# A change to a kernel

A Trainium2 kernel in Tile. Each change is traced through the code before it is run; then its result is given, and at the end why.

## The inputs

From the reference program:

~~~python
D_MODEL = 1024
BATCH = 1
SEQ = 256
DEPTH = 1
ATT_HEADS = 8
HEAD_DIM = 64
ATT_WIDTH = ATT_HEADS * HEAD_DIM
MOBA_BLOCK = 256
MOBA_TOPK = 3
Q_CHUNK = 64
ATT_SCALE = 1.0 / math.sqrt(HEAD_DIM)
SSM_WIDTH = D_MODEL // 2
SSM_GROUP = 16
SSM_GROUPS = SSM_WIDTH // SSM_GROUP
SSM_STATE = 64
DT_MIN = 1e-3
DT_MAX = 1e-1
D_FF = 2816
N_ADA = 9
EPS = 1e-6
NEG = -1e30
IN_SPLITS = [ATT_WIDTH, 2 * ATT_WIDTH, 3 * ATT_WIDTH, 3 * ATT_WIDTH + SSM_WIDTH,
             3 * ATT_WIDTH + SSM_WIDTH + D_MODEL]
IN_COLS = 3 * ATT_WIDTH + SSM_WIDTH + 2 * D_MODEL
kernel_name = "hybrid_moba_s5_macaron_adaln"
_first_inputs = setup_inputs
_narrow_inputs = setup_inputs
~~~

The reference program's inputs, by name, type and shape:

~~~text
x: float32 [1, 256, 1024]
c: float32 [1, 1024]
w_ada: float32 [1, 1024, 9216]
b_ada: float32 [1, 9216]
norm_ffn1: float32 [1, 1024]
w_ffn1_in: float32 [1, 1024, 5632]
w_ffn1_out: float32 [1, 2816, 1024]
norm_mix: float32 [1, 1024]
w_in: float32 [1, 1024, 4096]
lam_re: float32 [1, 32, 64]
lam_im: float32 [1, 32, 64]
log_dt: float32 [1, 32]
ssm_b_re: float32 [1, 32, 64, 16]
ssm_b_im: float32 [1, 32, 64, 16]
ssm_c_re: float32 [1, 32, 16, 64]
ssm_c_im: float32 [1, 32, 16, 64]
ssm_d: float32 [1, 512]
w_glu: float32 [1, 512, 512]
b_glu: float32 [1, 512]
w_br_att: float32 [1, 512, 1024]
w_br_ssm: float32 [1, 512, 1024]
w_out: float32 [1, 1024, 1024]
norm_ffn2: float32 [1, 1024]
w_ffn2_in: float32 [1, 1024, 5632]
w_ffn2_out: float32 [1, 2816, 1024]
norm_final: float32 [1024]
~~~

## The kernel

This version passes the check below. Parts that the changes do not touch are left out, as marked.

~~~python
import math
from collections import deque
from contextlib import ExitStack
import concourse.bass as bass
import concourse.tile as tile
from concourse import mybir
from concourse._compat import with_exitstack
from concourse.masks import make_identity
F32 = mybir.dt.float32
F32R = mybir.dt.float32r
I32 = mybir.dt.int32
AF = mybir.ActivationFunctionType
ALU = mybir.AluOpType
S = 256
D = 1024
FF = 2816
KD = D // 128
NPAIR = FF // 256
HEADS = 8
SCALE = 0.125
EPS = 1e-6
MAGIC = 12582912.0
NC4 = S // 4
NRAW = 4
LATE = 6
NSPLIT = 5
AHEAD = 4
FILL_DELAY = 4
PUMP = 1
MIX_ADA = (0, 0, 1, 1, 1, 1, 1, 1, 1, 1, 1, 1, 1, 1)
HOLD = 3
RAWS = 2
KTILES = 7
WARM = (10, 0, 2, 2, 4)
HOOKS = ((3, 6, 7, 9), (6, 9, 10, 11))
ORDERED = 2
E_ = mybir.EngineType
MAN = None
STREAMED = ("h_hi", "h_lo", "big0", "big1", "ssm_L", "ssm_Pr", "ssm_Pi")
FILL = (
# ... lines 41 to 46 left out
PADW = 32
WN = 128
@with_exitstack
def kernel_body(ctx, tc, T, out):
    nc = tc.nc
    parts = {}
    def part(name):
        parts[name] = ctx.enter_context(tc.tile_pool(name=name, bufs=1))
        return parts[name]
    part("const")
    place = {}
    for i in range(5):
        for t in (STREAMED if i == 0 else ()) + (f"a{i}",):
            place[t] = f"str{i}"
        for t in FILL[i] if i < 4 else ():
            place[t] = f"fill{i}"
    part("str0").tile([128, PAD0 // 4], F32, name="pad0")
# ... lines 64 to 68 left out
    part("wts").tile([128, PADW // 4], F32, name="padw")
    place.update(w_hi="wts", w_lo="wts")
    pool = part("pool")
    class Const:
        def tile(self, shape, dt, name):
            return parts[place.get(name, "const")].tile(shape, dt, name=name)
    const = Const()
    psum = ctx.enter_context(tc.tile_pool(name="psum", bufs=1, space=bass.MemoryType.PSUM))
    def bank(i):
        return psum.tile([128, 512], F32, tag=f"bank{i}", name=f"bank{i}")
    def sb(tag, shape, dt=F32, bufs=1, name=None):
        return parts[place.get(tag, "pool")].tile(shape, dt, tag=tag, name=name or tag, bufs=bufs)
    x, w_ada, w_in = T["x"], T["w_ada"][0], T["w_in"][0]
    NFF = FF // 128
    raw_items = []
    quanta = []
    def add_unit(view, srcs, halves):
        raw_items.append(("w", view, srcs))
        for f in halves:
            quanta.append((len(raw_items) - 1, f))
    def in_unit(w, c0):
        add_unit(
            [KD, 256], [(slice(None), w[:, c0:c0 + 256].rearrange("(k p) c -> p k c", p=128))],
            [lambda r: r[:, :, 0:128], lambda r: r[:, :, 128:256]],
        )
    def two_unit(w, c0, c1):
        add_unit(
            [KD, 256],
            [(slice(128 * i, 128 * i + 128), w[:, c:c + 128].rearrange("(k p) c -> p k c", p=128))
             for i, c in enumerate((c0, c1))],
            [lambda r: r[:, :, 0:128], lambda r: r[:, :, 128:256]],
        )
    def row_unit(w, k0):
        add_unit(
            [2, D], [(slice(None), w[k0 * 128:(k0 + 2) * 128, :].rearrange("(k p) c -> p k c", p=128))],
            [lambda r: r[:, 0:1, :], lambda r: r[:, 1:2, :]],
        )
    def ada_unit(v, j):
        raw_items.append(("a", [2, D], [(
            slice(None),
            w_ada[j * 256:(j + 1) * 256, v * D:(v + 1) * D].rearrange("(k p) c -> p k c", p=128),
        )], v, j))
    def ada_block(b):
        raw_items.append(("b", [KD, 256], [
            (slice(128 * n, 128 * n + 128),
             w_ada[:, v * D + b * 128:v * D + (b + 1) * 128].rearrange("(k p) c -> p k c", p=128))
            for n, v in enumerate((1, 0))
        ]))
    def ffn_plan(first):
        if first:
            pairs = [(first,)] + [(j, j + 1) for j in range(first + 1, NFF, 2)]
            outs = [2, 2, 4] + [2] * (len(pairs) - 3)
        else:
            pairs = [(j, j + 1) for j in range(0, NFF, 2)]
            outs = [0] + [2] * (len(pairs) - 1)
        plan, o = [], 0
        for p, n in zip(pairs, outs):
            plan.append(("in", p))
            for _ in range(min(n, NFF - HOLD - o)):
                plan.append(("out", o))
                o += 1
# ... lines 130 to 133 left out
    def ffn_units(w_gu, w_down, first, spread):
# ... lines 135 to 144 left out
        for kind, a in ffn_plan(first) + [("out", o) for o in range(NFF - HOLD, NFF)]:
            if kind == "in":
                if len(a) == 2:
                    units.append(lambda a=a: in_unit(w_gu, a[0] * 128))
                    units.append(lambda a=a: in_unit(w_gu, FF + a[0] * 128))
                else:
                    units.append(lambda a=a: two_unit(w_gu, a[0] * 128, FF + a[0] * 128))
            elif a % 2 == 0:
                units.append(lambda a=a: row_unit(w_down, a))
        total, put, room = len(spread), 0, len(units) - 5
        for n, u in enumerate(units):
            u()
            while put < total and put * room < total * (n + 1):
                ada_unit(*spread.popleft())
                put += 1
    ffn_units(T["w_ffn1_in"][0], T["w_ffn1_out"][0], KTILES, [(v, j) for v in (2, 4, 3) for j in range(4)])
    mix_ada = deque((v, j) for v in (5, 7, 6) for j in range(4))
    def mix_sprinkle(n=1):
        for _ in range(n):
            if mix_ada:
                ada_unit(*mix_ada.popleft())
    def quarter_units(w, n):
        for j in range(n):
            add_unit(
                [4, 512], [(slice(None), w[:, j * 512:(j + 1) * 512].rearrange("(k p) c -> p k c", p=128))],
                [lambda r: r[:, :, 0:256], lambda r: r[:, :, 256:512]],
            )
    def v_units():
        for j in range(2):
            add_unit(
                [4, 512], [(slice(None), w_in[j * 512:(j + 1) * 512, 1024:1536].rearrange("(k p) c -> p k c", p=128))],
                [lambda r: r[:, 0:2, :], lambda r: r[:, 2:4, :]],
            )
# ... lines 178 to 198 left out
    held = {}
    def load():
        while state["loaded"] < len(raw_items):
# ... lines 202 to 204 left out
            ring = held.setdefault(own, [])
            size = 4 if own else NRAW
            if len(ring) >= size and ring[-size] not in done:
                break
            ring.append(i)
            if own:
                slot, src = item[1] % 4, item[2]
                fc = src.shape[2]
                if slot < 2:
                    r = [sb(f"a{1 + 2 * slot + n}", [128, 1, fc]) for n in range(2)]
                    for n in range(2):
                        nc.sync.dma_start(out=r[n], in_=src[:, n:n + 1, :])
                else:
                    g = sb(f"ssm_G{slot - 2}", [128, 2, fc])
                    nc.sync.dma_start(out=g, in_=src)
                    r = [g[:, n:n + 1, :] for n in range(2)]
            else:
                a, b = item[1]
                r = sb("raw", [128, 2048], bufs=NRAW)[:, 0:a * b].rearrange("p (a b) -> p a b", a=a)
# ... lines 224 to 227 left out
    def consume_ada(i):
# ... lines 229 to 233 left out
        for k in range(2):
            cs = csil[:, 2 * j + k, 0:1]
            if j == 0 and k == 0:
                nc.vector.tensor_scalar(a, r[:, k, :], cs, None, op0=ALU.mult)
            else:
                nc.vector.scalar_tensor_tensor(out=a, in0=r[:, k, :], scalar=cs, in1=a, op0=ALU.mult, op1=ALU.add)
        if j == 3:
            ada_done(v)
    def finish(i):
        done.add(i)
        load()
    def run_ada(i):
        while i < len(raw_items) and raw_items[i][0] == "a" and i not in done:
            consume_ada(i)
            finish(i)
            i += 1
    def split_hi(k):
        i, view = quanta[k]
        r = view(raw_tiles[i])
        a, b = r.shape[1:]
        hi = sb("w_hi", [128, 1024], F32R, bufs=NSPLIT)[:, 0:a * b].rearrange("p (a b) -> p a b", a=a)
        nc.scalar.copy(hi, r)
        state["split"] += 1
        return k, r, hi
    def split_lo(k, r, hi):
        i = quanta[k][0]
        a, b = r.shape[1:]
        lo = sb("w_lo", [128, 1024], F32R, bufs=NSPLIT)[:, 0:a * b].rearrange("p (a b) -> p a b", a=a)
        nc.vector.tensor_tensor(out=lo, in0=r, in1=hi.bitcast(F32), op=ALU.subtract)
        split_tiles[k] = (hi, lo)
        if k + 1 == len(quanta) or quanta[k + 1][0] != i:
            raw_tiles.pop(i)
            finish(i)
            run_ada(i + 1)
    def ensure_split(q):
        while state["split"] <= min(q, len(quanta) - 1) and quanta[state["split"]][0] in raw_tiles:
            split_lo(*split_hi(state["split"]))
    def fill(force=False):
        if pe_fill and (force or pe_fill[0][0] <= state["q"]):
            pe_fill.popleft()[1]()
    def nextq(ahead=AHEAD):
        q = state["q"]
        state["q"] += 1
        ensure_split(q + ahead)
        assert q in split_tiles
        return split_tiles.pop(q)
    def mm3(o, st, mv, first, last):
        nc.tensor.matmul(o, st[0], mv[0], start=first, stop=False)
        nc.tensor.matmul(o, st[0], mv[1], start=False, stop=False)
        nc.tensor.matmul(o, st[1], mv[0], start=False, stop=last)
    rows = [const.tile([n, 128], F32, name=f"rows{i}") for i, n in enumerate((8, 80, 56))]
# ... lines 285 to 291 left out
    def small_loads():
        r0 = 0
        for nm in ("lam_re", "lam_im"):
            nc.gpsimd.dma_start(out=rows[2][r0:r0 + 16, :], in_=T[nm][0].rearrange("(i g) p -> i (g p)", g=2))
            r0 += 16
        for nm, n in (("norm_mix", 8), ("norm_ffn2", 8), ("ssm_d", 4), ("b_glu", 4)):
            nc.gpsimd.dma_start(out=rows[2][r0:r0 + n, :], in_=T[nm].rearrange("o (k p) -> (o k) p", p=128))
            r0 += n
        nc.gpsimd.dma_start(out=ldt2, in_=T["log_dt"].rearrange("o (i g) -> (o g) i", g=2))
    ones = const.tile([128, 128], F32, name="ones")
    nc.vector.memset(ones, 1.0)
    one1 = ones[:, 0:1]
    mhalf = const.tile([128, 2], F32, name="mhalf")
    nc.vector.memset(mhalf, -0.5)
    ident = const.tile([128, 128], F32, name="ident")
    make_identity(nc, ident)
    csil = const.tile([128, KD, 32], F32, name="csil")
    nc.gpsimd.memset(csil, 0.0)
    xT = const.tile([128, KD, S], F32, name="xT")
    ldt2 = const.tile([2, 16], F32, name="ldt2")
    sel = const.tile([2, 2, 64], F32, name="sel")
    cols0 = const.tile([128, 80], F32, name="cols0")
    cols = const.tile([128, 56], F32, name="cols")
    bada = cols0[:, 0:72].rearrange("p (v k) -> p v k", k=KD)
    ldt = const.tile([128, 16], F32, name="ldt")
    norm_cols = {1: cols0[:, 72:80], 4: cols[:, 32:40], 7: cols[:, 40:48]}
    hbglu = const.tile([128, 4], F32, name="hbglu")
    dq = const.tile([128, 16], F32, name="dq")
    lam_r, lam_i = cols[:, 0:16], cols[:, 16:32]
    def small_inputs():
        p = bank(7)
        nc.tensor.transpose(p[:, 0:56], rows[2], ident[0:56, 0:56])
        nc.tensor.matmul(p[:, 64:80], sel.rearrange("k a b -> k (a b)"), ldt2, start=True, stop=True)
        nc.vector.tensor_copy(cols, p[:, 0:56])
        nc.vector.tensor_copy(ldt, p[:, 64:80])
        nc.vector.tensor_scalar(hbglu, cols[:, 52:56], 0.5, None, op0=ALU.mult)
        dv = dq.rearrange("p (j n) -> p j n", n=4)
        for n in range(4):
            nc.scalar.copy(dv[96:128, :, n], cols[32 * n:32 * n + 32, 48:52])
    ada = {v: const.tile([128, KD], F32, name=f"ada{v}") for v in range(9)}
    def ada_cols(v, p, ks):
        o, b, g = ada[v][:, ks], bada[:, v, ks], norm_cols[v][:, ks] if v in norm_cols else None
        if len(p.shape) == 3:
            o, b, g = (z if z is None else z.rearrange("p (q n) -> p q n", n=2) for z in (o, b, g))
        if v in norm_cols:
            nc.vector.scalar_tensor_tensor(out=o, in0=p, scalar=1.0, in1=b, op0=ALU.add, op1=ALU.add)
            nc.vector.tensor_tensor(out=o, in0=o, in1=g, op=ALU.mult)
        else:
            nc.vector.tensor_tensor(out=o, in0=p, in1=b, op=ALU.add)
            if v % 3 == 2:
                nc.vector.tensor_scalar(o, o, 0.5, None, op0=ALU.mult)
    def spacer():
        p = bank(state["bank"])
        nc.tensor.transpose(p[:, 0:8], rows[0], ident[0:8, 0:8])
    def ada_done(v):
        a = acc.pop(v)
        def sums():
            p = bank(state["bank"])
            for q in range(4):
                nc.tensor.matmul(
                    p[32 * q:32 * q + 32, 0:256], ones[:, 0:32], a[:, q * 256:(q + 1) * 256], start=True, stop=True,
                    tile_position=(0, 32 * q),
                )
            rs = sb("ada_rows", [128, 256])
            nc.scalar.copy(rs, p[:, 0:256])
            pe_fill.appendleft((state["q"] + 1, lambda: turn_rows(rs)))
        def turn_rows(rs):
            p = bank(state["bank"])
            for n in range(2):
                nc.tensor.transpose(p[:, n * 128:n * 128 + 128], rs[:, n * 128:(n + 1) * 128], ident)
            ada_cols(v, p[:, 0:256].rearrange("p (n q c) -> p q n c", n=2, q=4)[:, :, :, 0], slice(0, KD))
            pe_fill.append((state["q"] + 2, spacer))
        pe_fill.append((state["q"] + FILL_DELAY, sums))
# ... lines 365 to 378 left out
    def ada_block_cols(b):
        a = block_sb.pop(b)
        p = bank(7)
        for n in range(2):
            nc.tensor.matmul(p[:, n:n + 1], a[:, n * 128:(n + 1) * 128], one1, start=True, stop=True)
        ks = slice(b, b + 1)
        ada_cols(1, p[:, 0:1], ks)
        ada_cols(0, p[:, 1:2], ks)
    def rstd_of(sums):
        r = sb("rstd", [128, 4], bufs=2)
        nc.vector.tensor_scalar(r[:, 0:2], sums, 1.0 / D, EPS, op0=ALU.mult, op1=ALU.add)
        nc.gpsimd.tensor_tensor(out=r[:, 2:4], in0=r[:, 0:2], in1=mhalf, op=ALU.pow)
        return r[:, 2:4]
    def rstd_rows(r, p):
        dg = sb("diag", [128, S])
        nc.vector.tensor_tensor(
            out=dg.rearrange("p (t c) -> p t c", t=2), in0=ident.unsqueeze(1).to_broadcast([128, 2, 128]),
            in1=r.unsqueeze(2).to_broadcast([128, 2, 128]), op=ALU.mult,
        )
        nc.tensor.matmul(p[:, 0:S], ones, dg, start=True, stop=True)
        return p[:, 0:S]
    def new_h():
        return sb("h_hi", [128, KD, S], F32R), sb("h_lo", [128, KD, S], F32R)
    def make_h(h, l, rb, ks):
        A, B = ada[3 * l + 1], ada[3 * l]
        pend = []
        def low():
            k, t = pend.pop(0)
            nc.vector.scalar_tensor_tensor(
                out=h[1][:, k, :], in0=t, scalar=B[:, k:k + 1], in1=h[0][:, k, :].bitcast(F32),
                op0=ALU.add, op1=ALU.subtract,
            )
# ... lines 411 to 421 left out
    def hk(h, k):
        return h[0][:, k, :], h[1][:, k, :]
    def tile_b(o, w, h, nk, c0=0):
        hi, lo = w
        for k in range(nk):
            mm3(o, (hi[:, k, c0:c0 + 128], lo[:, k, c0:c0 + 128]), hk(h, k), k == 0, k == nk - 1)
    def out_banks():
        bs = [bank(4 + j) for j in range(4)]
        return [bs[j // 2][:, (j % 2) * S:(j % 2) * S + S] for j in range(KD)]
    def proj_mm(ob, w, a, j, first, last):
        mm3_o = ob[j]
        wj = (w[0][:, 0, j * 128:(j + 1) * 128], w[1][:, 0, j * 128:(j + 1) * 128])
        nc.tensor.matmul(mm3_o, wj[0], a[0], start=first and j % 2 == 0, stop=False)
        nc.tensor.matmul(mm3_o, wj[0], a[1], start=False, stop=False)
        nc.tensor.matmul(mm3_o, wj[1], a[0], start=False, stop=last and j % 2 == 1)
    def tail_group(g, ob, ws, acts, gate):
        js = (2 * g, 2 * g + 1)
        for n in range(HOLD):
            for j in js:
                proj_mm(ob, ws[n], acts[n], j, False, n == HOLD - 1)
        def add():
            for j in js:
                nc.vector.scalar_tensor_tensor(
                    out=xT[:, j, :], in0=ob[j], scalar=gate[:, j:j + 1], in1=xT[:, j, :], op0=ALU.mult, op1=ALU.add
                )
        return add
    def add_to(o, a):
        nc.vector.tensor_tensor(out=o, in0=o, in1=a, op=ALU.add)
    def square(g, sq):
        nc.scalar.activation(sq, xT[:, 2 * g:2 * g + 2, :], AF.Square)
    def token_sums(p, parts, first=True, last=True):
        for n, z in enumerate(parts):
            for t in range(2):
                nc.tensor.matmul(
                    p[:, t:t + 1], z[:, t * 128:(t + 1) * 128], one1, start=(first and n == 0 and t == 0),
                    stop=(last and n == len(parts) - 1 and t == 1),
                )
        return p[:, 0:2]
    def proj_tail(ob, ws, acts, gate, each):
        sq = sb("h_lo", [128, KD // 2, 2, S])
        for g in range(KD // 2):
            tail_group(g, ob, ws, acts, gate)()
            each(g)
            square(g, sq[:, g])
            if g == 2:
                add_to(sq[:, 0], sq[:, 1])
                add_to(sq[:, 0], sq[:, 2])
        add_to(sq[:, 0], sq[:, 3])
        return lambda: [sq[:, 0, n, :] for n in range(2)]
    def final_tail(ob, ws, acts, gate, each):
        total, sq = sb("silu", [128, 2, S]), sb("act_f", [128, 2, S])
        for g in range(2):
            tail_group(g, ob, ws, acts, gate)()
            square(g, sq if g else total)
            each(g)
        add_to(total, sq)
        with tc.manual_schedule():
            p = bank(2)
            for g in range(2, 4):
                add = tail_group(g, ob, ws, acts, gate)
                if g == 3:
                    token_sums(p, [total[:, n, :] for n in range(2)], True, False)
                add()
                sq = sb(f"a{g}", [128, 2, S])
# ... lines 486 to 489 left out
                if g == 2:
                    last = sq
            r = rstd_of(token_sums(p, [sq[:, n, :] for n in range(2)], False, True))
            each(2)
            each(3)
        return r
    XW = S + 2
    def raw_rows(l, first_tag):
        A, B = ada[3 * l + 1], ada[3 * l]
# ... lines 499 to 506 left out
        def each(g):
            for n in range(2):
                j = 2 * g + n
                hi, lo = xg[g][:, n, 0, 0:S], xg[g][:, n, 1, 0:S]
                nc.scalar.activation(hi, xT[:, j, :], AF.Copy, scale=A[:, j:j + 1])
                stt(lo, xT[:, j, :], A[:, j:j + 1], hi.bitcast(F32), ALU.mult, ALU.subtract)
        return xg, each
    def raw_pair(xg, bs, ahead=AHEAD, mid=None, late=None):
        w = [nextq(ahead)]
        if mid:
            mid()
        w.append(nextq(ahead))
        for k in range(KD):
            if late and k == LATE:
                late()
            for (hi, lo), b in zip(w, bs):
                x_hi, x_lo = xg[k // 2][:, k % 2, 0], xg[k // 2][:, k % 2, 1]
                mm3(b[:, 0:XW], (hi[:, k, :], lo[:, k, :]), (x_hi, x_lo), k == 0, k == KD - 1)
    turn = ExitStack()
    def act_tile(g):
        return sb(f"a{g % 5}", [128, 2, 2, S], F32R)
    def ffn_evac(dst, pg, pu, f):
        hi, lo = dst[:, :, 0, :], dst[:, :, 1, :]
        nc.scalar.activation(f, pg, AF.Silu)
        nc.vector.tensor_tensor(out=f, in0=f, in1=pu, op=ALU.mult)
        nc.scalar.copy(hi, f)
        nc.vector.tensor_tensor(out=lo, in0=f, in1=hi.bitcast(F32), op=ALU.subtract)
    def evac_tile(g):
        return sb(("silu", "act_f")[g % 2], [128, 2, S])
    def ffn(h, gate, first, step, each, prepare=None, raw=None, final=False):
        acts = {}
        ng = 0 if first else 4
        raws = 0 if first else 2 * RAWS
        if first:
            pb = [bank(b) for b in range(first)]
            for kb in range(KD):
                order = ExitStack()
                if kb < ORDERED:
                    order.enter_context(tc.manual_schedule(engines=MAN))
                w = [nextq(1), nextq(0)]
                for n in range(2):
                    his, los = (z[:, 0] for z in w[n])
                    passes = ((his, 0), (his, 1), (los, 0))
                    for m in range(first * 3):
                        b, y = (m % first, m // first) if kb < ORDERED else divmod(m, 3)
                        if m % 3 == 0:
                            i = n * first + m // 3
# ... lines 554 to 558 left out
                        nc.tensor.matmul(
                            pb[b][:, n * S:(n + 1) * S], z[:, b * 128:(b + 1) * 128], h[hl][:, kb, :],
                            start=(kb == 0 and n == 0 and y == 0), stop=(kb == KD - 1 and n == 1 and y == 2),
                        )
                order.close()
            for b in range(first):
                if b % 2 == 0:
                    at, ev = act_tile(ng), evac_tile(ng)
                    ng += 1
                d = at[:, b % 2:b % 2 + 1]
                p3 = pb[b].rearrange("p (a b) -> p a b", a=2)
                ffn_evac(d, p3[:, 0:1, :], p3[:, 1:2, :], ev[:, b % 2:b % 2 + 1, :])
                acts[b] = (d[:, 0, 0, :], d[:, 0, 1, :])
        ob = None
        for kind, a in ffn_plan(first):
            if kind == "in":
                if a[0] < raws:
                    at = act_tile(ng)
                    ng += 1
                    raw(a[0] // 2, at)
                    for i, j in enumerate(a):
                        acts[j] = (at[:, i, 0, :], at[:, i, 1, :])
                    continue
                pg, pu = bank(0), bank(1)
                for p in (pg, pu):
                    for n in range(len(a)):
                        tile_b(p[:, n * S:(n + 1) * S], nextq(), h, KD)
                        step()
                at = act_tile(ng)
                ng += 1
                n = len(a)
                g3, u3 = (p.rearrange("p (a b) -> p a b", a=2)[:, 0:n, :] for p in (pg, pu))
                ffn_evac(at[:, 0:n], g3, u3, evac_tile(ng)[:, 0:n, :])
                for i, j in enumerate(a):
                    acts[j] = (at[:, i, 0, :], at[:, i, 1, :])
            else:
                if ob is None:
                    ob = out_banks()
# ... lines 597 to 600 left out
        while pe_fill:
            fill(True)
        ws = [nextq(ahead=NSPLIT - 1 - i) for i in range(HOLD)]
        each = each()
        if not final:
            turn.enter_context(tc.manual_schedule())
        return (final_tail if final else proj_tail)(
            ob, ws, [acts[NFF - HOLD + i] for i in range(HOLD)], gate, each
        )
    P16 = [128, 16]
    ssm = {}
    prep_ok = [True]
    def small(name, shape=P16):
        return const.tile(list(shape), F32, name=name)
    scr_n = iter(range(1000))
    def tt(o, a, b, op):
        nc.vector.tensor_tensor(out=o, in0=a, in1=b, op=op)
    def stt(o, a, s, b, op0, op1):
        nc.vector.scalar_tensor_tensor(out=o, in0=a, scalar=s, in1=b, op0=op0, op1=op1)
    def ts1(o, a, s0, op0, s1=None, op1=None):
        if op1 is None:
            nc.vector.tensor_scalar(o, a, s0, None, op0=op0)
        else:
            nc.vector.tensor_scalar(o, a, s0, s1, op0=op0, op1=op1)
    def scratch(n):
        return [const.tile(P16, F32, name=f"scr{next(scr_n)}") for _ in range(n)]
    def exp_exact(o, a):
        t, k, r, p = scratch(4)
        ts1(r, a, 88.0, ALU.min, -87.0, ALU.max)
        yield
        ts1(t, r, 1.0 / math.log(2.0), ALU.mult, MAGIC, ALU.add)
# ... lines 632 to 649 left out
    PI_A = 3.140625
    PI_B = 0.0009670257568359375
    PI_C = 6.277114152908325e-07
# ... lines 653 to 684 left out
    def together(*gens):
        gens = list(gens)
        while gens:
            for g in list(gens):
                if next(g, gens) is gens:
                    gens.remove(g)
                else:
                    yield
    def cmul(o_r, o_i, a_r, a_i, b_r, b_i, tmp):
        tt(o_r, a_r, b_r, ALU.mult)
        tt(tmp, a_i, b_i, ALU.mult)
        yield
        tt(o_i, a_r, b_i, ALU.mult)
        tt(o_r, o_r, tmp, ALU.subtract)
        yield
        tt(tmp, a_i, b_r, ALU.mult)
        tt(o_i, o_i, tmp, ALU.add)
        yield
    def csq(o_r, o_i, a_r, a_i):
        t, = scratch(1)
        tt(t, a_i, a_i, ALU.mult)
        stt(o_i, a_r, 2.0, a_i, ALU.mult, ALU.mult)
        tt(o_r, a_r, a_r, ALU.mult)
        tt(o_r, o_r, t, ALU.subtract)
    b_buf = sb("kT", [128, 3, 16, 16])
    b_raw, ptmp = [b_buf[:, 0], b_buf[:, 1]], b_buf[:, 2]
    pc_buf = sb("qT", [128, 4, 16, 16])
    pcs = [[pc_buf[:, 2 * i], pc_buf[:, 2 * i + 1]] for i in range(2)]
    c_raw = [sb(n, [128, 4, 2, 64]) for n in ("ssm_Pr", "ssm_Pi")]
    def ssm_loads():
        for i, nm in enumerate(("ssm_b_re", "ssm_b_im")):
            nc.sync.dma_start(out=b_raw[i], in_=T[nm][0].rearrange("(i g) p c -> (g p) i c", g=2))
        for i, nm in enumerate(("ssm_c_re", "ssm_c_im")):
            nc.sync.dma_start(out=c_raw[i][:, :, 0, :], in_=T[nm][0].rearrange("(j g) c p -> (g c) j p", g=8))
            nc.gpsimd.tensor_copy(c_raw[i][:, :, 1, :], c_raw[i][:, :, 0, :])
    def bc(a, n):
        return a.unsqueeze(2).to_broadcast([128, 16, n])
    Gp = [sb(f"big{i}", [128, 16, 4, 2, 16]) for i in range(2)]
    def ssm_prep():
# ... lines 724 to 755 left out
        R = sb("ssm_R", [128, 16, NC4])
        yield
        yield
        nc.scalar.copy(R, bc(mag, NC4))
        nc.gpsimd.memset(R[:, :, 0:1], 0.0)
        ssm["R"] = R
        yield
        pw = pcs
        def place(dst, tau, srcs):
            for d, s in zip(dst, srcs):
                for g in range(2):
                    nc.scalar.copy(d[64 * g:64 * g + 64, :, tau, g, :], s[64 * g:64 * g + 64])
# ... lines 768 to 782 left out
        for i in range(2):
# ... lines 784 to 789 left out
            for g in range(2):
                rs = slice(64 * g, 64 * g + 64)
                for d in (Cc[i][rs], Cm[i][rs, :, g, :]):
                    nc.scalar.activation(d, pv[rs, :, g, :], AF.Copy, scale=-1.0 if i else 1.0)
            yield
        G = [sb(f"ssm_G{i}", [128, 16, 128]) for i in range(2)]
        for i in range(2):
            for q in range(4):
# ... lines 798 to 806 left out
                yield
        ssm["G"] = G
        p = bank(2)
        for j in range(4):
# ... lines 811 to 826 left out
        L = ssm_L
        pq = p.rearrange("p (i c) -> p i c", c=32)
        k0 = sb("ssm_U", [128, 16, 32])
        hi = slice(96, 128)
        tt(k0[hi], ident[hi, 96:128].unsqueeze(1).to_broadcast([32, 16, 32]),
           dq[hi].unsqueeze(2).to_broadcast([32, 16, 32]), ALU.mult)
        tt(k0[hi], k0[hi], pq[hi], ALU.add)
        for t0 in range(4):
            rs = slice(32 * t0, 32 * t0 + 32)
            for t1 in range(t0, 4):
                s = 3 - (t1 - t0)
                src = k0[hi] if s == 3 else pq[32 * s:32 * s + 32]
                nc.scalar.copy(L[rs, :, t1, :], src)
        ssm["L"] = L
        yield
        H = [sb(f"big{i}", [128, 16, 4, 2, 16]) for i in range(2)]
# ... lines 843 to 847 left out
        for n in range(4):
# ... lines 849 to 862 left out
            yield
        ssm["H"] = H
        E = [(si, co)]
        e_r, e_i = co, si
        for n in range(2):
            n_r, n_i = small(f"e{n}r"), small(f"e{n}i")
            csq(n_r, n_i, e_r, e_i)
            e_r, e_i = n_r, n_i
        Pr = sb("ssm_Pr", [128, 16, NC4])
        Pi = sb("ssm_Pi", [128, 16, NC4])
        tm = Cm[0].rearrange("p i g c -> p i (g c)")
        nc.gpsimd.memset(Pr[:, :, 0:1], 1.0)
        nc.gpsimd.memset(Pi[:, :, 0:1], 0.0)
        yield
        k = 1
        while k < NC4:
            yield from cmul(Pr[:, :, k:2 * k], Pi[:, :, k:2 * k], Pr[:, :, 0:k], Pi[:, :, 0:k],
                 bc(e_r, k), bc(e_i, k), tm[:, :, 0:k])
            k *= 2
            if k < NC4:
                n_r, n_i = small(f"e{k}kr"), small(f"e{k}ki")
                csq(n_r, n_i, e_r, e_i)
                e_r, e_i = n_r, n_i
            yield
        ssm["P"] = (Pr, Pi)
    dist = const.tile([128, S], F32, name="dist")
    def attn_consts():
        di = sb("h_t", [128, S], I32, bufs=3)
        nc.gpsimd.iota(di, pattern=[[-1, S]], base=128, channel_multiplier=1)
        nc.vector.tensor_copy(dist, di)
        nc.gpsimd.affine_select(
            out=dist, in_=dist, compare_op=ALU.is_ge, fill=1.0e32, base=128,
            pattern=[[-1, S]], channel_multiplier=1,
        )
    def prepare(kb, i):
        at = HOOKS[kb == 1]
        if i == at[0]:
            ada_block_mm(kb)
        if i == at[1]:
            ada_block_cols(kb)
            make_h(h, 0, rb0, (kb,))
        if i == at[2]:
            ensure_split(2 * kb)
        if i == at[3]:
            ensure_split(2 * kb + 1)
        if i > 2 and kb > 1:
            pump(1, True)
    start = ExitStack()
    start.enter_context(tc.manual_schedule())
    warm_p = bank(6)
    def warm(n):
        for _ in range(n):
            nc.tensor.matmul(warm_p[:, 0:WN], ones, ones[:, 0:1].to_broadcast([128, WN]), start=True, stop=True)
    warm(WARM[0])
    nc.scalar.activation(const.tile([128, 1], F32, name="act0"), one1, AF.Silu)
# ... lines 918 to 920 left out
    ss = const.tile([128, 2], F32, name="ss0")
    xb = [bank(j) for j in range(4)]
    def x_copy(j, engine):
        engine(xT[:, 2 * j:2 * j + 2, :].rearrange("p a b -> p (a b)"), xb[j])
    for t in range(2):
        nc.scalar.activation(sb("ssm_L", [128, D]), xn[t], AF.Square, accum_out=ss[:, t:t + 1])
        for k in range(KD):
            c0 = (k % 2) * S + t * 128
            nc.tensor.transpose(xb[k // 2][:, c0:c0 + 128], xn[t][:, k * 128:(k + 1) * 128], ident)
        warm(WARM[1 + t])
    x_copy(0, nc.vector.tensor_copy)
    r0 = rstd_of(ss)
    for j in range(1, 4):
        x_copy(j, nc.scalar.copy)
    colp = bank(7)
    nc.tensor.transpose(colp[:, 0:80], rows[1], ident[0:80, 0:80])
    nc.vector.tensor_copy(cols0, colp[:, 0:80])
    ada_block_mm(0)
    warm(WARM[3])
    rbp = rstd_rows(r0, bank(4))
    rb0 = sb("at_bias", [128, S])
    nc.vector.tensor_copy(rb0, rbp)
    h = new_h()
    w0 = split_hi(0)
    ada_block_cols(0)
    warm(WARM[4])
    make_h(h, 0, rb0, (0,))
    split_lo(*w0)
    ensure_split(1)
    small_loads()
    nc.gpsimd.memset(sel, 1.0)
    nc.gpsimd.affine_select(
        out=sel, in_=sel, compare_op=ALU.is_equal, fill=0.0, base=0, pattern=[[-1, 2], [0, 64]], channel_multiplier=1
    )
    Cm = [sb(f"v{i}", [128, 16, 2, 16]) for i in range(2)]
    ssm_L = sb("ssm_L", [128, 16, 4, 32])
    for g in Gp + Cm + [ssm_L]:
        nc.gpsimd.memset(g, 0.0)
    start.close()
    prep = ssm_prep()
    def step1():
        fill()
        pump(PUMP)
    def pump(n, early=False):
        for _ in range(n):
            if prep_ok[0] or not early:
                next(prep, None)
    xg = []
    def raw_start(l, first_tag):
        g, f = raw_rows(l, first_tag)
        xg[:] = g
        return f
    def scaled(o, p, rb, bias, c):
        nc.vector.tensor_tensor(out=o, in0=p[:, 0:S], in1=rb, op=ALU.mult)
        nc.vector.tensor_copy(bias[:, c:c + 1], p[:, S:S + 1])
    def norm_pair(total, b, bs):
        rb, p = sb("at_bias", [128, S]), bank(b)
        r = rstd_of(token_sums(p, total()))
        dg = sb("diag", [128, S])
        def mid():
            nc.vector.tensor_tensor(
                out=dg.rearrange("p (t c) -> p t c", t=2), in0=ident.unsqueeze(1).to_broadcast([128, 2, 128]),
                in1=r.unsqueeze(2).to_broadcast([128, 2, 128]), op=ALU.mult,
            )
        def late():
            nc.tensor.matmul(p[:, 256:512], ones, dg, start=True, stop=True)
            nc.scalar.copy(rb, p[:, 256:512])
        raw_pair(xg, bs, 2, mid, late)
        turn.close()
        return rb
    total = ffn(h, ada[2], KTILES, step1, lambda: raw_start(1, 2), prepare=prepare)
    qT = sb("qT", [128, 4, S])
    qb = sb("rawb", [128, 8])
    pairs = [[bank(0), bank(1)], [bank(4), bank(5)], [bank(6), bank(7)]]
    raw_pair(xg, pairs[0], 2)
    rb = norm_pair(total, 2, pairs[1])
    for _ in prep:
        pass
    kT = sb("kT", [128, 4, S])
    attn_consts()
    def raw_evac(n):
        for c in range(2):
            j = 2 * n + c
            t = sb("act_f", [128, 2, S])[:, c, :]
            scaled(t, pairs[n][c], rb, qb, j)
            nc.scalar.activation((qT, kT)[j // 4][:, j % 4, :], t, AF.Identity, bias=qb[:, j:j + 1])
    raw_evac(0)
    raw_pair(xg, pairs[2])
    raw_evac(1)
    pairs.append([bank(0), bank(1)])
    raw_pair(xg, pairs[3])
    raw_evac(2)
    raw_evac(3)
    h = new_h()
    make_h(h, 1, rb, range(KD))
    vb = [bank(2), bank(3)]
    vt = [sb(f"v{t}", [128, 512]) for t in range(2)]
    for q in range(4):
        w = nextq()
        for kk in range(2):
            k = 2 * q + kk
            for t in range(2):
                ts = slice(t * 128, (t + 1) * 128)
                mm3(vb[t], (h[0][:, k, ts], h[1][:, k, ts]), (w[0][:, kk, :], w[1][:, kk, :]), k == 0, k == KD - 1)
    for t in range(2):
        nc.scalar.copy(vt[t], vb[t])
    pe_fill.appendleft((0, spacer))
    U = sb("ssm_U", [128, 16, NC4 + 1])
    nc.gpsimd.memset(U[:, :, 0:1], 0.0)
    for j in range(4):
        p = bank(4 + j)[:, 0:S]
        tile_b(p, nextq(), h, KD)
        fill()
        pv = p.rearrange("p (c t) -> p t c", t=4)
        for n in range(4):
            for t in range(4):
                o = U[32 * t:32 * t + 32, 4 * j + n, 1:NC4 + 1]
                i_ = pv[32 * n:32 * n + 32, t, :]
                if t < 2:
                    nc.scalar.copy(o, i_)
                else:
                    nc.vector.tensor_copy(o, i_)
    S_b = {}
    def s_mm(f):
        S_b[f] = (bank(2), bank(3))
        for i in range(8):
            for n in range(2):
                nc.tensor.matmul(
                    S_b[f][n][:, i * 64:(i + 1) * 64], ssm["G"][n][:, 8 * f + i, :],
                    U[:, 8 * f + i, 0:NC4], start=True, stop=True,
                )
    Xs = {}
    scan_b = []
    def scan(f):
        Pr, Pi = (t[:, 8 * f:8 * f + 8, :] for t in ssm["P"])
        Rf = ssm["R"][:, 8 * f:8 * f + 8, :].rearrange("p a b -> p (a b)")
        sr, si = (b.rearrange("p (a b) -> p a b", a=8) for b in S_b[f])
        shp = [128, 8, NC4]
        ac = sb(f"a{f}", [128, 2] + shp[1:])
        a, c = ac[:, 0], ac[:, 1]
        if f == 0:
            scan_b.append(sb("a3", [128, 2] + shp[1:]))
        b = scan_b[0][:, f]
        flat = lambda z: z.rearrange("p a b -> p (a b)")
        tt(a, Pr, sr, ALU.mult)
        tt(b, Pi, si, ALU.mult)
        tt(a, a, b, ALU.add)
        tt(c, Pr, si, ALU.mult)
        tt(b, Pi, sr, ALU.mult)
        tt(c, c, b, ALU.subtract)
        yield
        z = sb("a2", [128, 2] + shp[1:])
        zr, zi = z[:, 0], z[:, 1]
        nc.vector.tensor_tensor_scan(out=flat(zr), data0=Rf, data1=flat(a), initial=0.0, op0=ALU.mult, op1=ALU.add)
        nc.vector.tensor_tensor_scan(out=flat(zi), data0=Rf, data1=flat(c), initial=0.0, op0=ALU.mult, op1=ALU.add)
        xr, xi = a, c
        tt(xr, Pr, zr, ALU.mult)
        yield
        tt(b, Pi, zi, ALU.mult)
        tt(xr, xr, b, ALU.subtract)
        tt(xi, Pr, zi, ALU.mult)
        tt(b, Pi, zr, ALU.mult)
        tt(xi, xi, b, ALU.add)
        Xs[f] = (xr, xi)
        yield
    Y_b = {}
    def y_mm(f, m):
        if m == 0:
            Y_b[f] = bank(2 + f)
        jj, t = divmod(m, 4)
        o = Y_b[f][:, jj * S + t * NC4:jj * S + (t + 1) * NC4]
        for y in range(3):
            for n in range(4):
                i = 4 * jj + n
                ii = 8 * f + i
                if y < 2:
                    st, mv = ssm["H"][y][:, ii, t].rearrange("p g c -> p (g c)"), Xs[f][y][:, i, :]
                else:
                    st, mv = ssm["L"][:, ii, t, :], U[:, ii, 1:NC4 + 1]
                nc.tensor.matmul(
                    o[32 * n:32 * n + 32], st, mv, start=(y == 0), stop=(y == 2), tile_position=(0, 32 * n)
                )
    yg = {}
    def gelu(f):
        if f == 0:
            yt = sb("a2", [128, 4, S])
            yg.update({j: yt[:, j, :] for j in range(4)})
        for j in range(2):
            nc.scalar.activation(
                yg[2 * f + j].rearrange("p (c t) -> p t c", t=4),
                Y_b[f][:, j * S:(j + 1) * S].rearrange("p (t c) -> p t c", t=4), AF.Gelu_apprx_tanh,
            )
    at_s = []
    sc_b = {}
    pn = {}
    ya = []
    pv_b = {}
    def qk_mm(hd):
        j, o = hd // 2, 64 * (hd % 2)
        p = bank(0)
        sc_b[hd] = p
        nc.tensor.matmul(p[:, 0:128], qT[o:o + 64, j, 0:128], kT[o:o + 64, j, 0:128], start=True, stop=True)
        nc.tensor.matmul(p[:, 128:384], qT[o:o + 64, j, 128:256], kT[o:o + 64, j, :], start=True, stop=True)
    def softmax(hd):
        p = sc_b.pop(hd)
        bt = sb("at_bias", [128, S])
        nc.scalar.mul(bt, dist, -(2.0 ** -(hd + 1)) / SCALE)
        if not at_s:
            at_s.append(sb("a4", [128, 2, 512]))
        s = at_s[0][:, hd % 2, 0:384]
        st = sb("at_st", [128, 8], bufs=2)
        e = sb("at_e", [128, 384], bufs=2)
        regs = [(slice(0, 128), slice(128, 256)), (slice(128, 384), slice(0, 256))]
        for n, (r, b) in enumerate(regs):
            nc.vector.tensor_tensor_reduce(
                out=s[:, r], in0=bt[:, b], in1=p[:, r], scale=1.0, scalar=-3.0e38,
                op0=ALU.add, op1=ALU.max, accum_out=st[:, n:n + 1],
            )
        nc.vector.tensor_scalar(st[:, 2:4], st[:, 0:2], -SCALE, None, op0=ALU.mult)
        for n, (r, b) in enumerate(regs):
            nc.scalar.activation(
                e[:, r], s[:, r], AF.Exp, bias=st[:, 2 + n:3 + n], scale=SCALE, accum_out=st[:, 4 + n:5 + n]
            )
        nc.vector.reciprocal(st[:, 6:8], st[:, 4:6])
        for n, (r, b) in enumerate(regs):
            nc.vector.tensor_scalar(e[:, r], e[:, r], st[:, 6 + n:7 + n], None, op0=ALU.mult)
        pn[hd] = e
    pts = {}
    def p_t(hd):
        e = pn.pop(hd)
        p = bank(1)
        for n in range(3):
            nc.tensor.transpose(p[:, n * 128:(n + 1) * 128], e[:, n * 128:(n + 1) * 128], ident)
        t = sb(("silu", "act_f")[hd % 2], [128, 384])
        nc.scalar.copy(t[:, 0:256], p[:, 0:256])
        nc.scalar.copy(t[:, 256:384], p[:, 256:384])
        pts[hd] = t
    def pv_mm(hd):
        if hd % 2 == 0:
            return
        j = hd // 2
        p = bank(7)
        pv_b[j] = p
        if not ya:
            ya.extend(sb(n, [128, 4, S], F32R) for n in ("ssm_Pr", "ssm_Pi"))
        for n in range(2):
            for i in (hd - 1, hd):
                o = 64 * (i % 2)
                cs = slice(i * 64, i * 64 + 64)
                if n == 0:
                    nc.tensor.matmul(p[o:o + 64, 0:256], vt[0][:, cs], pts[i][:, 0:256], start=True, stop=False)
                else:
                    nc.tensor.matmul(p[o:o + 64, 128:256], vt[1][:, cs], pts.pop(i)[:, 256:384], start=False, stop=True)
        if hd % 2 == 1:
            pp = pv_b.pop(j)[:, 0:S]
            nc.scalar.copy(ya[0][:, j, :], pp)
            nc.vector.tensor_tensor(out=ya[1][:, j, :], in0=pp, in1=ya[0][:, j, :].bitcast(F32), op=ALU.subtract)
    s_mm(0)
    sg = [scan(0), scan(1)]
    gt = [sb(f"ssm_G{i}", [128, KD, S]) for i in range(2)]
    events = {}
    state["bank"] = 1
    def at(n, f, *a):
        events.setdefault(n, []).append((f, a))
    for hd in range(8):
        n = 2 * hd - (hd > 6)
        at(n, qk_mm, hd)
        at(n, softmax, hd)
        at(n + 1, p_t, hd)
        at(n + 2, pv_mm, hd)
    for n in range(3):
        at(n, lambda: next(sg[0], None))
        at(n + 2, lambda: next(sg[1], None))
    at(1, s_mm, 1)
    narrow = deque((f, m) for f in range(2) for m in range(8))
    at(12, gelu, 0)
    at(13, gelu, 1)
    for n in range(16):
        g, j = divmod(n, 8)
        p = bank(4 + n % 3)[:, 0:S]
        hi, lo = nextq()
        for k in range(KD):
            mm3(p, (hi[:, k, :], lo[:, k, :]), hk(h, k), k == 0, k == KD - 1)
            if n > 5 and k % 3 == 1 and narrow:
                y_mm(*narrow.popleft())
        nc.scalar.activation(gt[g][:, j, :], p, AF.Tanh, scale=0.5)
        for f, a in events.get(n, []):
            f(*a)
        fill()
    yy = (sb("h_hi", [128, KD, S], F32R), sb("h_lo", [128, KD, S], F32R))
    yh = [y[:, 0:4, :] for y in yy]
    ys = [y[:, 4:8, :] for y in yy]
    for j in range(4):
        nc.scalar.copy(yh[0][:, j, :], yg[j])
        nc.vector.tensor_tensor(out=yh[1][:, j, :], in0=yg[j], in1=yh[0][:, j, :].bitcast(F32), op=ALU.subtract)
    def glu():
        for q in range(2):
            p = bank(2 + q)
            w = nextq()
            tgs = sb(f"a{q}", [128, 2, S])
            for c in range(2):
                tile_b(p[:, c * S:(c + 1) * S], w, yh, 4, c * 128)
            for c in range(2):
                j = 2 * q + c
                pp = p[:, c * S:(c + 1) * S]
                tg = tgs[:, c, :]
                nc.scalar.activation(tg, pp, AF.Tanh, bias=hbglu[:, j:j + 1], scale=0.5)
                stt(tg, tg, 1.0, yg[j], ALU.add, ALU.mult)
                nc.scalar.activation(ys[0][:, j, :], tg, AF.Copy, scale=0.5)
                stt(ys[1][:, j, :], tg, 0.5, ys[0][:, j, :].bitcast(F32), ALU.mult, ALU.subtract)
    glu()
    m1 = sb("big0", [128, KD, S])
    for q in range(4):
        p = bank(4 + q)
        w = nextq()
        for c in range(2):
            tile_b(p[:, c * S:(c + 1) * S], w, ya, 4, c * 128)
        fill()
        p3 = p.rearrange("p (a b) -> p a b", a=2)
        stt(m1[:, 2 * q:2 * q + 2, :], gt[0][:, 2 * q:2 * q + 2, :], 1.0, p3, ALU.add, ALU.mult)
    mg = (sb("big1", [128, KD, S], F32R), sb("ssm_L", [128, KD, S], F32R))
    for q in range(4):
        p = bank(4 + q)
        w = nextq()
        for c in range(2):
            tile_b(p[:, c * S:(c + 1) * S], w, ys, 4, c * 128)
        fill()
        p3 = p.rearrange("p (a b) -> p a b", a=2)
        js = slice(2 * q, 2 * q + 2)
        mt = sb(f"a{3 + q % 2}", [128, 2, S])
        stt(mt, gt[1][:, js, :], 1.0, p3, ALU.add, ALU.mult)
        tt(m1[:, js, :], m1[:, js, :], mt, ALU.add)
        nc.scalar.copy(mg[0][:, js, :], m1[:, js, :])
        tt(mg[1][:, js, :], m1[:, js, :], mg[0][:, js, :].bitcast(F32), ALU.subtract)
    state["bank"] = 3
    ob = out_banks()
    for k in range(KD - HOLD):
        w = nextq()
        for j in range(KD):
            proj_mm(ob, w, (mg[0][:, k, :], mg[1][:, k, :]), j, k == 0, False)
        fill()
    while pe_fill:
        fill(True)
    ws = [nextq(ahead=NSPLIT - 1 - i) for i in range(HOLD)]
    ks = range(KD - HOLD, KD)
    each = raw_start(2, 0)
    turn.enter_context(tc.manual_schedule())
    total = proj_tail(ob, ws, [(mg[0][:, k, :], mg[1][:, k, :]) for k in ks], ada[5], each)
    fb = {}
    nc.sync.dma_start(out=rows[0], in_=T["norm_final"].rearrange("(k p) -> k p", p=128))
    nf = const.tile([128, KD], F32, name="nf")
    def final_gain():
        p = bank(3)
        nc.tensor.transpose(p[:, 0:KD], rows[0], ident[0:8, 0:8])
        nc.vector.tensor_copy(nf, p[:, 0:KD])
    pe_fill.append((state["q"] + 8, final_gain))
    def each(g):
        if g == 0:
            for t in range(2):
                for c in range(2):
                    fb[t, c] = bank((0, 1, 4, 5)[2 * t + c])
        for j in (2 * g, 2 * g + 1):
            z = sb("h_t", [128, S], bufs=3)
            nc.scalar.activation(z, xT[:, j, :], AF.Copy, scale=nf[:, j:j + 1])
            for t in range(2):
                nc.tensor.transpose(
                    fb[t, j // 4][:, (j % 4) * 128:(j % 4 + 1) * 128], z[:, t * 128:(t + 1) * 128], ident
                )
    h = new_h()
    rb = []
    def raw2(i, act):
        bg, bu = [bank(0), bank(1)], [bank(2), bank(3)]
        b = sb("rawc", [128, 4], bufs=2)
        raw_pair(xg, bg, 2 if i == 0 else AHEAD)
        if i == 0:
            rb.append(norm_pair(total, 6, bu))
        s, f = evac_tile(0), evac_tile(1)
        for c in range(2):
            scaled(s[:, c, :], bg[c], rb[0], b, c)
            nc.scalar.activation(s[:, c, :], s[:, c, :], AF.Silu, bias=b[:, c:c + 1])
        if i:
            raw_pair(xg, bu)
        for c in range(2):
            scaled(f[:, c, :], bu[c], rb[0], b, 2 + c)
            stt(f[:, c, :], f[:, c, :], b[:, 2 + c:3 + c], s[:, c, :], ALU.add, ALU.mult)
        hi, lo = act[:, :, 0, :], act[:, :, 1, :]
        nc.scalar.copy(hi, f)
        nc.vector.tensor_tensor(out=lo, in0=f, in1=hi.bitcast(F32), op=ALU.subtract)
        if i == RAWS - 1:
            make_h(h, 2, rb[0], range(KD))
    r = ffn(h, ada[8], 0, fill, lambda: each, raw=raw2, final=True)
    for t in range(2):
        o = sb(("ssm_Pr", "ssm_Pi")[t], [128, D])
        for c in range(2):
            cs = slice(c * 512, (c + 1) * 512)
            if t:
                nc.scalar.activation(o[:, cs], fb[t, c], AF.Copy, scale=r[:, t:t + 1])
            else:
                nc.vector.tensor_scalar(o[:, cs], fb[t, c], r[:, t:t + 1], None, op0=ALU.mult)
            nc.sync.dma_start(out=out[0, t * 128:(t + 1) * 128, cs], in_=o[:, cs])
_INS = ["x", "c", "w_ada", "b_ada", "norm_ffn1", "w_ffn1_in", "w_ffn1_out", "norm_mix", "w_in",
# ... lines 1322 to 1324 left out
_OUTS = [((1, 256, 1024), "float32")]
def kernel(**inputs):
# ... lines 1327 to 1333 left out
    for name in _INS:
        a = _np.ascontiguousarray(inputs[name])
        arrays[f"in_{name}_dram"] = a
        args[name] = nc.dram_tensor(f"in_{name}_dram", a.shape, _mybir.dt.from_np(a.dtype), kind="ExternalInput").ap()
    outs = []
    for i, (shape, dtype) in enumerate(_OUTS):
        dt = _mybir.dt.from_np(_np.dtype(dtype))
        outs.append(nc.dram_tensor(f"out_{i}_dram", shape, dt, kind="ExternalOutput").ap())
# ... lines 1342 to 1346 left out
~~~

## The check

Each version is built for the chip and then run in the instruction-level simulator with its race detector on. The run must end, and the outputs must be finite and agree with the reference within bounds. A version can fail by a data race, a semaphore race, a deadlock, NaN or inf, wrong values, a read of memory that it has not written, or a refusal by the build. The simulator fills memory that was never written with NaN and refuses most reads of bytes that still belong to an earlier tile. Tile gives a tile its slot at its first write; tiles of one tag take their slots in the order in which the code first writes them, while other ready work may be reordered; a deadlock over slots is found when the kernel is built.

## Change 1, to the kernel above

~~~diff
--- before.py
+++ after.py
@@ -1025,6 +1025,8 @@
     for t in range(2):
         nc.scalar.copy(vt[t], vb[t])
     pe_fill.appendleft((0, spacer))
+    gates = ExitStack()
+    gates.enter_context(tc.manual_schedule(engines={E_.PE}))
     U = sb("ssm_U", [128, 16, NC4 + 1])
     nc.gpsimd.memset(U[:, :, 0:1], 0.0)
     for j in range(4):
@@ -1115,12 +1117,15 @@
     pn = {}
     ya = []
     pv_b = {}
-    def qk_mm(hd):
-        j, o = hd // 2, 64 * (hd % 2)
-        p = bank(0)
-        sc_b[hd] = p
-        nc.tensor.matmul(p[:, 0:128], qT[o:o + 64, j, 0:128], kT[o:o + 64, j, 0:128], start=True, stop=True)
-        nc.tensor.matmul(p[:, 128:384], qT[o:o + 64, j, 128:256], kT[o:o + 64, j, :], start=True, stop=True)
+    def qk_mm(j):
+        for i in range(2):
+            sc_b[2 * j + i] = bank(6 * i)
+        for c, r in ((slice(0, 128), slice(0, 128)), (slice(128, 384), slice(128, 256))):
+            for i in range(2):
+                o = 64 * i
+                nc.tensor.matmul(
+                    sc_b[2 * j + i][:, c], qT[o:o + 64, j, r], kT[o:o + 64, j, 0:r.stop], start=True, stop=True
+                )
     def softmax(hd):
         p = sc_b.pop(hd)
         bt = sb("at_bias", [128, S])
@@ -1148,7 +1153,7 @@
     pts = {}
     def p_t(hd):
         e = pn.pop(hd)
-        p = bank(1)
+        p = bank((1, 7)[hd % 2])
         for n in range(3):
             nc.tensor.transpose(p[:, n * 128:(n + 1) * 128], e[:, n * 128:(n + 1) * 128], ident)
         t = sb(("silu", "act_f")[hd % 2], [128, 384])
@@ -1182,31 +1187,39 @@
     state["bank"] = 1
     def at(n, f, *a):
         events.setdefault(n, []).append((f, a))
-    for hd in range(8):
-        n = 2 * hd - (hd > 6)
-        at(n, qk_mm, hd)
-        at(n, softmax, hd)
-        at(n + 1, p_t, hd)
-        at(n + 2, pv_mm, hd)
+    qk_mm(0)
+    for i in range(2):
+        softmax(i)
+    at(2, s_mm, 1)
     for n in range(3):
         at(n, lambda: next(sg[0], None))
         at(n + 2, lambda: next(sg[1], None))
-    at(1, s_mm, 1)
+    for j in range(4):
+        n = 3 * j + (j > 0)
+        for i in range(2):
+            at(n + 3, p_t, 2 * j + i)
+            at(n + 5, pv_mm, 2 * j + i)
+    for j in range(1, 4):
+        n = 3 * j + 1
+        at(n, qk_mm, j)
+        for i in range(2):
+            at(n, softmax, 2 * j + i)
     narrow = deque((f, m) for f in range(2) for m in range(8))
-    at(12, gelu, 0)
-    at(13, gelu, 1)
+    at(11, gelu, 0)
+    at(14, gelu, 1)
     for n in range(16):
         g, j = divmod(n, 8)
-        p = bank(4 + n % 3)[:, 0:S]
+        p = bank(4 + n % 2)[:, 0:S]
         hi, lo = nextq()
         for k in range(KD):
             mm3(p, (hi[:, k, :], lo[:, k, :]), hk(h, k), k == 0, k == KD - 1)
-            if n > 5 and k % 3 == 1 and narrow:
+            if n > 7 and k % 3 == 1 and narrow:
                 y_mm(*narrow.popleft())
         nc.scalar.activation(gt[g][:, j, :], p, AF.Tanh, scale=0.5)
         for f, a in events.get(n, []):
             f(*a)
         fill()
+    gates.close()
     yy = (sb("h_hi", [128, KD, S], F32R), sb("h_lo", [128, KD, S], F32R))
     yh = [y[:, 0:4, :] for y in yy]
     ys = [y[:, 4:8, :] for y in yy]
~~~

### Trace

1. Hunks in the diff's order.
 - `gates` enters `tc.manual_schedule(engines={E_.PE})` before `U` and closes after the 16-trip gate loop, so TensorE instructions there follow code order.
 - `qk_mm` now takes a pair `j` and fills banks 0 and 6 through `bank(6 * i)`.
 - `p_t` alternates banks 1 and 7.
 - Events: `qk_mm(0)` and `softmax(0..1)` move ahead of the loop. `s_mm(1)` moves from trip 1 to trip 2. Later `qk_mm`, `softmax`, `p_t`, `pv_mm` and `gelu` get new trips.
 - The gate accumulators go from `bank(4 + n % 3)` to `bank(4 + n % 2)`.
 - `y_mm` starts at trip 8 instead of 6.

2. Score operands. For `j` = 0, `i` = 1: `o` = 64, `qT[64:128, 0, 0:128]` against `kT[64:128, 0, 0:128]` writes columns 0:128 of bank 6. The second pass uses `r` = 128:256, `kT[..., 0:256]`, columns 128:384, 256 wide. Each output stays inside a 512-column bank. Heads 0 and 1 contract on different row groups and write different banks. The Trainium skill's PSUM page says different row tiles must not write one bank at the same time, and the split into banks 0 and 6 satisfies that. `softmax` pops `sc_b[2j+i]` and reads `p[:, r]` with matching columns. Legal.

3. Event trips. With `n = 3*j + (j > 0)`: `n` = 0, 4, 7, 10. `p_t` runs at 3, 7, 10, 13 and `pv_mm` at 5, 9, 12, 15. `qk_mm(1..3)` and their softmaxes run at 4, 7, 10. At trip 7 the list holds `p_t(2)`, `p_t(3)` before `qk_mm(2)`, because the `p_t` loop registers first. `at_e` has `bufs=2`: pair 1 takes slots at trip 4, after `p_t(0)`, `p_t(1)` read them at trip 3; pair 2 at 7 follows `p_t(2..3)`. `pts` in `silu`/`act_f`: rewritten at 7, after `pv_mm(1)` at 5. At 10 and 13 they follow `pv_mm` at 9 and 12. These tags turn over in order.

4. Bank 7 sees `p_t` odd at 3, `pv_mm` at 5, `p_t` at 7, `pv_mm` at 9, and so on. Each tile is evacuated by ScalarE copies (and a VectorE subtract for `pv_mm`) written beside it, so the next tile waits on a release that precedes it in the code. Bank 1 is shared by `p_t` even and the `pe_fill` work through `state["bank"] = 1`, also in code order.

5. `y_mm`: trips 8 to 13 at `k` = 1, 4, 7 take three each: (0,0..2), (0,3..5), (0,6..7)+(1,0), (1,1..3), (1,4..6), (1,7). `gelu(0)` at 11 has all of f = 0 since trip 10; `gelu(1)` at 14 has all of f = 1 since 13. `Xs` is complete after `scan(1)`'s third step at trip 4. Banks 2 and 3 were last read by `scan(1)`'s first step at trip 2.

6. `s_mm(1)` at trip 2: it needs banks 2 and 3 back from `S_b[0]`. `scan(0)`'s first step, at trip 0, reads `sr` and `si`, which releases them. In trip 2's list `s_mm(1)` comes before `next(sg[1])`, so `S_b[1]` exists. That direction closes.

7. What else does `s_mm(1)` hold? It reads `ssm["G"][n][:, 8 * f + i, :]` for both n. `G = [sb(f"ssm_G{i}", [128, 16, 128]) ...]`, and the gate outputs are `gt = [sb(f"ssm_G{i}", [128, KD, S]) ...]`: same tag, same pool, `bufs=1`. The first write of `gt[0]` is trip 0's `nc.scalar.activation(gt[0][:, 0, :], p, AF.Tanh, scale=0.5)`. It takes the slot only after `G[0]` is released, and that release depends on all accessors of `G[0]`, including the `s_mm(1)` matmuls. So no gate Tanh of trips 0 and 1 can run before `s_mm(1)`.

8. Does anything on TensorE ahead of `s_mm(1)` need such a Tanh? The banks by trip are:
 - trip 0: bank 4
 - trip 1: bank 5
 - trip 2: bank 4 again, since `4 + 2 % 2` = 4.

 Tag `bank4` has one slot. Trip 2's first `mm3` writes a new `bank4` tile, so it waits for trip 0's tile to be released, and that tile is read by trip 0's Tanh. `s_mm(1)` is called from `events.get(2)`, after the `for k in range(KD)` loop of trip 2, so its matmuls stand behind trip 2's in code order.

9. The cycle: trip 2's matmuls wait for the `bank4` slot, held until Tanh(0). Tanh(0) waits for the `ssm_G0` slot, held by `G[0]` until `s_mm(1)`. `s_mm(1)` waits behind trip 2's matmuls on the TensorE stream. Could the scheduler lift `s_mm(1)` ahead? Its operands are ready, but `gates` is still open and fixes TensorE's order; it closes only after the loop.

10. Comparison with the earlier constants: `s_mm(1)` came at trip 1, trip 2 used bank 6, and bank 4 was first reused at trip 3. TensorE then reached `s_mm(1)` before any gate bank was needed again, and it was also free to reorder. All three margins went at once: two banks, trip 2, fixed order.

11. Remaining places. `ya` takes `ssm_Pr`/`ssm_Pi` at trip 5, after the last scan read at trip 4. `yt` takes `a2` at 11, after `z` of `scan(1)`. `turn` was closed in `norm_pair`, so the manual regions do not nest there. `E_` is `mybir.EngineType`, defined at the top. `ada_block_mm`, `load` and `consume_ada` are partly unseen, and the cycle does not rest on them.

12. Weighing: the operands, the event order and the other tags hold. The slot cycle between `bank4`, `ssm_G0` and the ordered TensorE stream is independent of timing and arises while slots are assigned, before any value is computed. The forecast is that the build meets a deadlock over slots at the third gate trip.

Verdict before the run: it deadlocks (chance of passing: 4 in 100).

### Result

The version deadlocked.

~~~text
DeadlockException: Deadlock detected!
Tile ssm_G0_3694 (needed by I-3756, InstActivation from kernel.py::1218) is waiting for a slot of tag 'ssm_G0' (without tag= or offset=, a tile's tag is its name) of pool 'pool' (bufs=1); all of that tag's slots are held by ssm_G0_1428.
Tile bank4_3810 (needed by I-3815, InstMatmult from kernel.py::281) is waiting for a slot of tag 'bank4' (without tag= or offset=, a tile's tag is its name) of pool 'psum' (bufs=1); all of that tag's slots are held by bank4_3727.
Tile w_hi_3873 (needed by I-3874, InstTensorCopy from kernel.py::255) is waiting for a slot of tag 'w_hi' (without tag= or offset=, a tile's tag is its name) of pool 'wts' (bufs=5); all of that tag's slots are held by w_hi_3574, w_hi_3619, w_hi_3728, w_hi_3771, w_hi_3811.
Tile at_bias_3979 (needed by I-3980, InstActivation from kernel.py::1132) is waiting for a slot of tag 'at_bias' (without tag= or offset=, a tile's tag is its name) of pool 'pool' (bufs=1); all of that tag's slots are held by at_bias_3967.
Tile raw_4001 (needed by I-4002, InstDMACopy from kernel.py::225) is waiting for a slot of tag 'raw' (without tag= or offset=, a tile's tag is its name) of pool 'pool' (bufs=4); all of that tag's slots are held by raw_3623, raw_3775, raw_3877, raw_3996.
If the tiles on a line above must be live at the same time, raise bufs= for their tag or give some of them another tag.
  line 1355, in kernel: with _tile.TileContext(nc) as tc:
~~~

## Trying a fix

Step 9 found this fault: `ssm_G0_3694` is the wait of `gt[0]`'s Tanh on `G[0]`, `ssm_G0_1428`, and `bank4_3810` is trip 2's accumulator behind trip 0's `bank4_3727`. `s_mm(1)` must precede trip 2's matmuls; trip 1's event list supplies that and keeps two gate banks.

~~~diff
--- before.py
+++ after.py
@@ -1191,5 +1191,5 @@
     for i in range(2):
         softmax(i)
-    at(2, s_mm, 1)
+    at(1, s_mm, 1)
     for n in range(3):
         at(n, lambda: next(sg[0], None))
~~~

At trip 1, `s_mm(1)` follows only gate matmuls in banks 4 and 5, and `scan(0)`'s first step has already read banks 2 and 3. Releasing `G[0]` then frees Tanh(0), and Tanh(0) frees `bank4` for trip 2. `scan(1)` still starts at trip 2, and no tile grows. The remaining risk is a second fault further along the fixed TensorE order, around the unseen ada accumulators or bank 7; that risk looks small. Chance of passing: 87 in 100.

The patched version passed the check.

The run confirms that moving `s_mm(1)` to trip 1 removes the deadlock; the patched version was not run on a chip. The patch cures the fault and gives up one trip of matmuls between `s_mm(0)` and `s_mm(1)`. "follows only gate matmuls" is false: `qk_mm(0)`, in banks 0 and 6, and trip 0's `fill()` also come first.

## Why change 1 failed

The deciding rule is in the message and the code: all slots of a tag are held, and the release stands behind the waiter on an ordered engine.

In the starting kernel `s_mm(1)` came at trip 1, and `4 + n % 3` first reused bank 4 at trip 3. The gate loop was also not under this manual order.

On a chip. The build stops while the instructions are being ordered, so no program exists and nothing reaches a chip.

The trace in hindsight. Steps 7 to 9 decided it, and they hold. The deadlock settles step 9's question whether the scheduler could lift `s_mm(1)`: it did not. The patched version changed one trip number and kept the two gate banks and the manual order, so these two can stand once `s_mm(1)` is placed earlier. The run named no second fault.

To carry over. When an engine's order is fixed and its accumulator banks are reused, find the last use of every earlier tile whose tag the evacuation reuses. If that use is on the ordered engine, or waits for work on it, check that this work is written before the first matmul that needs a bank back from that evacuation.
